# A change to a kernel

A Trainium2 kernel in Tile. Each change is traced through the code before it is run; then its result is given, and at the end why.

## The inputs

From the reference program:

~~~python
D_MODEL = 1024
BATCH = 1
SEQ = 512
DEPTH = 1
D_MIX = 2 * D_MODEL
D_CONV = D_MIX // 2
D_LRU = D_MIX - D_CONV
CONV_GROUPS = 8
LRU_HEADS = 8
LRU_HEAD_DIM = D_LRU // LRU_HEADS
CONV_KERNEL = 31
SHORT_CONV = 4
LRU_C = 8.0
D_IN = 3 * D_CONV + 2 * D_LRU
EPS = 1e-6
N_META = 16
GRID_W = 64
Q_BLOCK = 128
ROPE_THETA = 10000.0
MLA_HEADS = 4
Q_LORA = 256
KV_LORA = 128
NOPE_DIM = 128
ROPE_DIM = 64
V_DIM = 128
QK_DIM = NOPE_DIM + ROPE_DIM
GQA_HEADS = 4
GQA_KV_HEADS = 2
GQA_DIM = 128
AXIAL_HALF = GQA_DIM // 2
MLA_WIDTH = MLA_HEADS * V_DIM
GQA_WIDTH = GQA_HEADS * GQA_DIM
MIX_WIDTH = MLA_WIDTH + GQA_WIDTH
IN_SPLITS = (Q_LORA, KV_LORA, ROPE_DIM, GQA_HEADS * GQA_DIM, GQA_KV_HEADS * GQA_DIM, GQA_KV_HEADS * GQA_DIM)
IN_COLS = sum(IN_SPLITS)
IN_OFFSETS = tuple(int(o) for o in np.cumsum(IN_SPLITS)[:-1])
N_EXPERTS = 32
TOP_K = 4
D_FF = D_MODEL
SWIGLU_LIMIT = 7.0
SWIGLU_ALPHA = 1.702
RMS_EPS = 1e-6
LN_EPS = 1e-5
DEEPNORM_ALPHA = (2.0 * DEPTH) ** 0.25
def setup_inputs(seed=0):
    out = dict(first_inputs(seed))
    for name, value in second_inputs(seed + 1).items():
        if name != "x":
            out[name + "_2"] = value
    return out
def setup_inputs(seed=0):
    import zlib
    import numpy as np
    out = dict(_drawn_inputs(seed))
    spreads = {}
    factors = {'dw_b': 4.444,
     'cln_b': 6.888,
     'pw2_b': 3.803,
     'br': 8.0,
     'bi': 4.67,
     'g_q_a_2': 4.67,
     'g_q_gqa_2': 5.606,
     'g_k_gqa_2': 5.089,
     'b_router_2': 3.538,
     'b_gate_up_2': 8.0,
     'b_down_2': 6.41,
     'ln2_b_2': 2.853}
    for name, (base, spread) in spreads.items():
        noise = np.random.default_rng([zlib.crc32(name.encode()), seed]).standard_normal(out[name].shape)
        drawn = base * np.exp(spread * noise) if base else spread * noise
        out[name] = __import__('jax').numpy.asarray(drawn.astype(out[name].dtype))
    for name, factor in factors.items():
        out[name] = (out[name] * factor).astype(out[name].dtype)
    return out
~~~

## The kernel

This version passes the check below. Parts that the changes do not touch are left out, as marked.

~~~python
from contextlib import ExitStack
import numpy as np
import concourse.bass as bass
import concourse.tile as tile
from concourse import mybir
from concourse._compat import with_exitstack
F32 = mybir.dt.float32
F32R = mybir.dt.float32r
BF16 = mybir.dt.bfloat16
I32 = mybir.dt.int32
AF = mybir.ActivationFunctionType
OP = mybir.AluOpType
# ... lines 13 to 17 left out
NK = S + NM
HK = NK // 2
# ... lines 20 to 30 left out
STATIC = 1
PAIRS = (3, 9)
SMALL = (1, 2, 4, 6, 8, 10, 12, 14, 16, 18, 20, 22, 24, 26, 27, 28, 29, 30, 31)
TINY = (1, 4, 10)
DR_V, DR_LX, DR_G, DR_S, DR_0 = 8, 2, 1, 6, 3
def _tables():
# ... lines 37 to 56 left out
    sq[:, 2] = (p[:, None] < p[None, :])
    sq[:, 3] = p[None, :] + f(BIG)
    sq[:, 4, 0] = p
    sq[:, 4, 1:33] = np.arange(32)[None, :]
    sq[:, 4, 33:65] = (p[:, None] % 32 == np.arange(32)[None, :])
    sq[:, 4, 65] = p % 32
    sq[:, 4, 66:70] = (p[:, None] // 32 == np.arange(4)[None, :])
    assert NE - 1 in SMALL and NE - 1 not in TINY
    moe = np.zeros((128, 72 + NE), f)
# ... lines 66 to 72 stand in the diff
    moe[:, 66] = least[p % NE]
    moe[:, 67:67 + NE] = least
    moe[:64, 68 + NE] = moe[64:, 70 + NE] = 1.0
    return {"t_rope": np.ascontiguousarray(rope.astype(f)), "t_sq": sq, "t_moe": moe}
class Weights:
    def __init__(self, nc, pools, slots):
# ... lines 79 to 85 stand in the diff
    def ready(self):
        return self.raw and self.raw[0][-1] == self.used
    def issue(self):
        if not self.todo:
            return
        loads, split, n, pieces, at = self.todo.pop(0)
        pool, tag = slot = self.slots.pop(0)
        t = pool.tile([128, 2048], F32, tag=tag, name="wraw", bufs=1)
        for view, src in loads:
            self.nc.sync.dma_start(out=view(t), in_=src() if callable(src) else src)
        self.raw.append((t, split, n, pieces, slot, at))
        self.raw.sort(key=lambda r: r[-1])
    def prefetch(self):
        while self.slots and self.todo:
            self.issue()
    def split(self):
        t, s, n, pieces, slot, _ = self.raw.pop(0)
        self.used += 1
        if not s:
            self.part.append((t, slot))
            return
        raw = (t, slot)
        if s != "both":
            self.slots.append(slot)
        pool, tag = slot = self.parts.pop(0)
        self.parts.append(slot)
        hi = pool.tile([128, 2048], F32R, tag=tag + "h", name="whi", bufs=1)
        lo = pool.tile([128, 2048], F32R, tag=tag + "l", name="wlo", bufs=1)
        self.part.append((hi, lo, *raw) if s == "both" else (hi, lo))
        def piece(i):
            c = slice(n * i // pieces, n * (i + 1) // pieces)
            self.nc.scalar.copy(out=hi[:, c], in_=t[:, c])
            self.nc.vector.tensor_tensor(out=lo[:, c], in0=t[:, c], in1=hi[:, c].bitcast(F32), op=OP.subtract)
            if i == pieces - 1 and s != "both":
                self.issue()
# ... lines 121 to 128 stand in the diff
    def beyond(self, n):
        while self.ready() and len(self.part) < n:
            if self.raw[0][1] and sum(not isinstance(u[1], tuple) for u in self.part) > 1:
                break
            self.split()
    def get(self, ahead=1):
        self.ahead(1 + ahead)
        return self.part.pop(0)
@with_exitstack
def block_kernel(ctx, tc, A, out, dbg=None, upto=99):
# ... lines 139 to 151 left out
    def psa(name="pa", shape=(128, 512)):
        return ps[0].tile(list(shape), F32, tag="a", name=name, bufs=ps[1])
    def pss(name="pss"):
        return ps[0].tile([128, 2, 512], F32, tag="s", name=name, bufs=ps[2])
    def warm(n, r):
        o = psa("warm")
        for i in range(n):
            pe.matmul(o, r[:, 0:128], r[:, 0:512], start=True, stop=True)
    def mm3(o, l, r, first, last):
        (lh, ll), (rh, rl) = l, r
        pe.matmul(o, lh, rh, start=first, stop=False)
        pe.matmul(o, lh, rl, start=False, stop=False)
        pe.matmul(o, ll, rh, start=False, stop=last)
    def split(pl, src, shape, tag, bufs=None, hi_engine=None):
        hi = pl.tile(shape, F32R, tag=tag + "h", name=tag + "h", bufs=bufs)
        lo = pl.tile(shape, F32R, tag=tag + "l", name=tag + "l", bufs=bufs)
        split_to(hi, lo, src)
        return hi, lo
    def split_to(hi, lo, src):
        act.copy(out=hi, in_=src)
        dve.tensor_tensor(out=lo, in0=src, in1=hi.bitcast(F32), op=OP.subtract)
    def bcast(v, pl, tag, bufs=None):
        t = pl.tile([128, D], F32, tag=tag, name=tag, bufs=bufs)
# ... lines 175 to 177 left out
    W = Weights(nc, wp, [(wp, f"wraw{i}") for i in range(RAW)])
    def flat(t):
# ... lines 180 to 182 left out
    def kn(k, n):
        return lambda t: t[:, :k * n].rearrange("p (k n) -> p k n", k=k)
    mod_w, w_in, w_out = A["mod_w"][0], A["w_in"][0], A["w_out"][0]
    def add_cols(w, c0, n=256):
        W.add((kn(8, n), w[:, c0:c0 + n].rearrange("(k p) n -> p k n", p=128)), n=8 * n)
    for c in range(8):
        nh = 2 if c == 0 else 1
        W.add(*[(lambda t, q_=q_, a=a, m=8 // nh: k8(t)[:, m * a:m * a + m, 128 * q_:128 * q_ + 128],
                 w_in[1024 // nh * a:1024 // nh * (a + 1), 1024 * q_ + 128 * c:1024 * q_ + 128 * c + 128]
                 .rearrange("(k p) n -> p k n", p=128)) for a in range(nh) for q_ in range(2)], pieces=nh)
    def add_gates(i):
        W.add(*[(lambda t, q_=q_: t[:, 256 * q_:256 * q_ + 256].rearrange("p (h e) -> p h e", h=2),
                 A[w][0, 2 * i:2 * i + 2].rearrange("h p e -> p h e")) for q_, w in enumerate(("wr", "wi"))], split=False)
# ... lines 196 to 201 left out
    for i in range(4):
        add_cols(A["pw2_w"][0], 256 * i)
        W.add((kn(2, 1024), mod_w[256 * i:256 * i + 256, 2048:3072].rearrange("(k p) n -> p k n", p=128)), split=False)
    for i in range(8):
        W.add((kn(2, 1024), w_out[256 * i:256 * i + 256, :].rearrange("(k p) n -> p k n", p=128)))
# ... lines 207 to 219 left out
    W.add((kn(1, 1024), w_kvb.rearrange("(k p) n -> p k n", p=128)), n=1024)
    b_gu, b_dn = A["b_gate_up_2"][0], A["b_down_2"][0]
    for hf in range(2):
        for g in (1, 0):
            W.add((kn(4, 512), w_o[512 * g:512 * g + 512, 512 * hf:512 * hf + 512]
                   .rearrange("(k p) n -> p k n", p=128)))
        if hf == 0:
            W.add(*[(lambda t, q_=q_: t[32 * q_:32 * q_ + 32, 0:D].rearrange("e (g n) -> e g n", g=2),
                     b_gu.rearrange("e (g c n) -> e g c n", g=2, c=2)[:, :, q_ // 2, :]) for q_ in range(4)],
                  *[(lambda t, q_=q_: t[32 * q_:32 * q_ + 32, D:D + 512], b_dn[:, 512 * (q_ // 2):512 * (q_ // 2) + 512])
                    for q_ in range(4)], split=False)
# ... lines 231 to 237 stand in the diff
    PLACES = [(p, k) for p, its_ in enumerate(PASSES) for k in range(len(its_))]
    PASS_OF = [p for p, _ in PLACES]
    def units(b):
# ... lines 241 to 254 stand in the diff
            add_unit(p, dn, u, of)
    FIRST = lambda e: (w_gu[0], w_dn[0])
    for p, dn, u in units(0):
        add_unit(p, dn, u, FIRST)
    for u in range(4):
        add_unit(0, True, u, FIRST, 8)
    stA, pX, st = ExitStack(), ExitStack(), ExitStack()
    pB = st.enter_context(tc.tile_pool(name="pB", bufs=1))
# ... lines 263 to 272 left out
    for k in range(8):
# ... lines 274 to 277 left out
        mod_u.append(t)
# ... lines 279 to 283 left out
    def row_load(i, r0, src):
        t = R3 if i == 3 else R[:, i, :]
        pool.dma_start(out=t[r0:r0 + src.shape[0], :], in_=src)
# ... lines 287 to 293 left out
    W.prefetch()
# ... lines 295 to 308 left out
    def columns(i):
        pt = psa("ptr")
        pe.transpose(pt[:, 0:128], R3 if i == 3 else R[:, i, :], ident)
        act.copy(out=C[:, i, :], in_=pt[:, 0:128])
# ... lines 313 to 329 left out
    ptc = psa("ptc")
# ... lines 331 to 343 left out
    for k in range(8):
        pt = psa("ptx")
        for i in range(4):
            pe.transpose(pt[:, 128 * i:128 * i + 128], xt[i][:, 128 * k:128 * k + 128], ident)
        act.copy(out=nT[:, k, :], in_=pt)
    for i in range(3):
        columns(i)
    for q_ in range(4):
        mod_add(7, 512 * q_, 512 * q_ + 512)
    W.ahead(1)
    for hf in range(2):
        pm = pss("pm")
# ... lines 356 to 366 left out
    hl = pB.tile([128, 8, S], F32R, tag="hl", name="hl")
# ... lines 368 to 372 left out
    for k in range(8):
        split_to(hh[:, k, :], hl[:, k, :], nT[:, k, :])
# ... lines 375 to 383 left out
    pY = stY.enter_context(tc.tile_pool(name="pY", bufs=1, side="right"))
    pA = stA.enter_context(tc.tile_pool(name="pA", bufs=1))
# ... lines 386 to 417 left out
    acc = pY.tile([128, 8, NK], F32, tag="acc", name="acc")[:, :, 0:S]
# ... lines 419 to 426 left out
    VV = 13
# ... lines 428 to 432 left out
    def add_up(c):
        summed.append(c)
        if len(summed) == 2:
            pool.tensor_tensor(out=csum, in0=acc[:, summed[0], :], in1=acc[:, c, :], op=OP.add)
        elif len(summed) > 2:
            pool.tensor_tensor(out=csum, in0=csum, in1=acc[:, c, :], op=OP.add)
    def conv31(c):
        v, st_ = vt[c], {}
        np_ = 30 if c in POOL_CONV else POOL_TAPS.get(c, 0)
        def start():
            st_["o"] = acc[:, c, :] if np_ == 30 else pss("pc")[:, 0, :]
            act.activation(out=st_["o"], in_=v[:, 30:30 + S], func=AF.Identity, scale=dw_col(30, c),
                           bias=dw_b[:, c:c + 1])
        def tap(j):
            dve.scalar_tensor_tensor(out=acc[:, c, :] if j == 29 and not np_ else st_["o"], in0=v[:, j:j + S],
                                     scalar=dw_col(j, c), in1=st_["o"], op0=OP.mult, op1=OP.add)
        def pool_tap(j):
            pr_ = spare[1][:, 2 * S:3 * S].bitcast(F32) if j or np_ == 30 else acc[:, c, :]
# ... lines 451 to 512 left out
    def gate_weights():
        t, slot = W.get(0)
# ... lines 515 to 519 left out
    def lru_gates(p):
        wri = gw.pop(0)
        for c in (2 * p, 2 * p + 1):
# ... lines 523 to 525 left out
            ix = ixs[c] = vv("ixs")[:, 0:S]
# ... lines 527 to 548 left out
    def gate_acc(i):
        wg, slot = W.get(0)
# ... lines 551 to 600 left out
        for q_ in range(2):
# ... lines 602 to 613 left out
    cl = pB.tile([128, 8, S], F32R, tag="hl", name="cl")
    for c in range(8):
        split_to(ch[:, c, :], cl[:, c, :], acc[:, c, :])
    yc = pY.tile([128, 8, NK], F32, tag="acc", name="yc")[:, :, 0:S]
    def yparts(u):
        ys = []
        for n in (2 * u, 2 * u + 1):
            src = yc[:, n, :] if n < 8 else ylru[:, n - 8, :]
            ys.append([pA.tile([128, S + 32], F32R, tag="vv", name="yb", bufs=VV)[:, 0:S] for _ in range(2)])
# ... lines 623 to 656 left out
    x2 = pB.tile([128, 4, D], F32, tag="hl", name="x2")
# ... lines 658 to 660 left out
        for q_ in range(2):
# ... lines 662 to 701 left out
    for slot in extra:
# ... lines 703 to 706 left out
    hT = [pY.tile([128, 8, NK], F32R, tag=t, name=n) for t, n in (("acc", "hTh"), ("ylru", "hTl"))]
# ... lines 708 to 719 left out
        for q_ in range(2):
# ... lines 721 to 736 left out
    def h_T(i):
        for a in range(2):
            pt = psa("pth")
# ... lines 740 to 742 left out
    def meta_T():
        pt = psa("pthm")
# ... lines 745 to 772 left out
    scr = pB.tile([128, 8, S], F32, tag="hl", name="scr").rearrange("p a b -> p (a b)")
# ... lines 774 to 814 left out
        for q_ in range(2):
# ... lines 816 to 829 left out
    def normed(zc, c0):
        o = pss("pbc")
        for i in range(5):
            m = 128 if i < 4 else NM
            f0 = 128 * i
            while f0 < 128 * i + m:
                f1 = min(128 * i + m, HK if f0 < HK else NK)
                q_ = f0 // HK
# ... lines 838 to 945 left out
        live = []
# ... lines 947 to 979 left out
        for q_ in range(2):
            mm3(pk[:, q_, 0:HK], [t[:, 256 * hd:256 * hd + 128] for t in wkv],
                [t[:, HK * q_:HK * q_ + HK] for t in kvn[0]], True, True)
        kn_[hd] = [pG.tile([128, NK], F32R, tag=f"kgp{hd % 2}{t}", name="kn") for t in "hl"]
# ... lines 984 to 986 left out
    def scores(hd, i):
        if hd >= 4:
            parts, sc = [(qgp[hd - 4], kgp[(hd - 4) // 2], 0, 128)], hd - 2
        else:
            b0 = 64 * (hd % 2)
            parts, sc = [(qn_[hd], kn_[hd], 0, 128), (qr[hd // 2], kr[0], b0, b0 + 64)], 1
        s_ = pss("psc")
        for q_ in range(2):
# ... lines 995 to 1012 left out
    def probs_T(hd, kt):
        m = 128 if kt < 4 else NM
        pt = psa("ptp")
# ... lines 1016 to 1032 left out
            osp.extend(pB.tile([128, 8, S], F32R, tag=t, name=n) for t, n in (("hl", "osh"), ("hh", "osl")))
# ... lines 1034 to 1045 left out
    def g_first(pair):
        if pair == 0:
# ... lines 1048 to 1050 left out
            pPs.append(st1.enter_context(tc.tile_pool(name="pP", bufs=1, side="right")))
# ... lines 1052 to 1067 left out
    sums = psa("sums")
# ... lines 1069 to 1073 left out
    staggered(vgs[3:] + [g_ahead()] + latent + [steps[x] for x in "K0 K1 Q0 Q1 Q2 Q3 A0 A1 F0 F1 S0 V1 S1 V2 S2 S3".split()])
# ... lines 1075 to 1077 left out
    for s_, hd in enumerate(heads):
        for kt in range(5):
# ... lines 1080 to 1089 left out
            pend.append((hd, kt))
            if ended:
                weighed(ended.pop())
            if len(pend) > LAG:
                values(*pend[0])
                if pend.pop(0)[1] == 4:
                    ended.append(heads[s_ - (kt < LAG)])
# ... lines 1097 to 1104 left out
    def o_scales():
        pso = psa("pso")
# ... lines 1107 to 1116 left out
    pK = ctx.enter_context(tc.tile_pool(name="pK", bufs=1, side="right"))
# ... lines 1118 to 1127 left out
    W.parts.insert(0, (pK, "wpart2"))
    W.slots += [(pK, f"wraw{RAW + i}") for i in range(RAWK)]
    W.prefetch()
    l1b = bcast(A["ln1_b_2"], pC, "l1b")
    xg2 = [pK.tile([128, D], F32, name=f"xg{i}") for i in range(2)]
    moe = pK.tile([128, 72 + NE], F32, name="moe")
    sp.dma_start(out=moe, in_=A["t_moe"])
    bias_p = pK.tile([128, D + 512], F32R, name="bias_p")
    def biases():
        t, slot = W.get(0)
# ... lines 1138 to 1141 left out
        for r in (32, 96):
            dve.tensor_tensor(out=bias_p[r:r + 32], in0=t[r:r + 32], in1=bias_p[r:r + 32].bitcast(F32), op=OP.subtract)
        W.release(slot)
    def add_bias(o, se, g, b=bias_p):
        for c in range(2):
            r = slice(64 * c, 64 * c + 64)
            pe.matmul(o[c], se[r], b[r, 512 * g:512 * g + 512], start=True, stop=False)
# ... lines 1149 to 1151 left out
    selr = pK.tile([128, NE], F32R, name="selr")
    act.copy(out=selr, in_=sq5[:, 4, 33:65])
    aux = pK.tile([128, 5, 4, NE], BF16, name="aux")
    for i in range(4):
        dve.memset(aux[:, 0, i, :], 128.0 * i - S)
    dve.tensor_copy(out=aux[:, 1], in_=sq5[:, 4, 0:1].unsqueeze(2).to_broadcast([128, 4, NE]))
# ... lines 1158 to 1161 left out
    def router_terms():
        p_ = pss("prt")[:, 0, :]
        for k in range(8):
            pe.matmul(p_[:, 0:NE], l1bc[:, k:k + 1].to_broadcast([128, 128]), rw[:, k, :], start=(k == 0), stop=(k == 7))
        dve.tensor_tensor(out=rw, in0=rw, in1=l1gc.unsqueeze(2).to_broadcast([128, 8, NE]), op=OP.mult)
# ... lines 1167 to 1191 left out
    def logits_T(i):
        pt = pss("pth1")
        hT1[i] = xg2[i % 2].rearrange("p (k n) -> p k n", k=8)
        for a in range(2):
            for k in range(4):
                pe.transpose(pt[:, a, 128 * k:128 * k + 128], hr[:, i, 512 * a + 128 * k:512 * a + 128 * k + 128], ident)
        for a in range(2):
            act.copy(out=hT1[i][:, 4 * a:4 * a + 4, :], in_=pt[:, a, :].rearrange("p (k n) -> p k n", k=4))
    plg = {}
    def logits(i):
        plg[i] = psa("plog")
# ... lines 1203 to 1219 left out
    for hf in range(2):
# ... lines 1221 to 1223 left out
        for i in range(4):
            pa, pb = psa("pwa"), psa("pwb")
            for g, p_, w in ((1, pb, wb), (0, pa, wa)):
# ... lines 1227 to 1236 left out
            for g, p_ in ((1, pb), (0, pa)):
# ... lines 1238 to 1243 left out
                if i:
                    top4(i - 1)
                else:
                    W.ahead(1)
            elif i == 1:
                biases()
            elif i == 2:
                W.ahead(1)
# ... lines 1252 to 1257 stand in the diff
    top4(3)
    affine1(3)
    pp_ = psa("ppos")
    for i in range(4):
        for j in range(i + 1):
            pe.matmul(pp_[:, NE * i:NE * i + NE], trib[:, 0 if j == i else 1], sel[:, j, :], start=(j == 0), stop=(j == i))
    for j in range(4):
        pe.matmul(pp_[:, 4 * NE:5 * NE], trib[:, 1], sel[:, j, :], start=(j == 0), stop=(j == 3))
# ... lines 1266 to 1271 left out
    posb = pK.tile([128, 4, NE], F32, name="posb")
    dve.scalar_tensor_tensor(out=posb, in0=sel, scalar=BIG, in1=pp_[:, 0:4 * NE].rearrange("p (i e) -> p i e", i=4),
                             op0=OP.mult, op1=OP.add)
    gs = pC.tile([128, 4], F32, name="gs")
    gf = pK.tile([128, 4, NE], F32, name="gf")
    def gates():
# ... lines 1278 to 1280 left out
        dve.scalar_tensor_tensor(out=gf, in0=gate, scalar=1.0 / ALPHA,
                                 in1=gs.unsqueeze(2).to_broadcast([128, 4, NE]), op0=OP.mult, op1=OP.mult)
    iotab = sq5[:, 3, :]
    nsl = [0]
    def onehot(place, nt=1):
        oh = pK.tile([128, 4, 128], BF16, tag="oh", name="oh", bufs=2)
        if nt > 1:
            w = 128 // nt
            dims = [128, 4, nt, w]
            dve.tensor_tensor(out=oh.rearrange("p i (h n) -> p i h n", h=nt),
                              in0=iotab[:, 0:w].unsqueeze(1).unsqueeze(1).to_broadcast(dims),
                              in1=place.unsqueeze(3).to_broadcast(dims), op=OP.is_equal)
            return oh
        dve.tensor_tensor(out=oh, in0=iotab.unsqueeze(1).to_broadcast([128, 4, 128]),
                          in1=place.to_broadcast([128, 4, 128]), op=OP.is_equal)
        return oh
    def rows_at(oh, cols, c0=0, c1=5):
        pi_ = psa("pidx")
        for i in range(4):
            pe.matmul(pi_[:, c0:c1], oh[:, i, :], cols(i)[:, c0:c1], start=(i == 0), stop=(i == 3))
        pi2 = pK.tile([128, 5], F32, tag="pi2", name="pi2", bufs=4)
        dve.tensor_copy(out=pi2[:, c0:c1], in_=pi_[:, c0:c1])
        return pi2
    def rows_of(pi_, nt=1):
        ix = pK.tile([128, 1], I32, tag="ix", name="ix", bufs=6)
        to = pK.tile([128, 1], F32, tag="tok", name="tok", bufs=2) if nt > 1 else ix
        dve.scalar_tensor_tensor(out=to, in0=pi_[:, 0:1], scalar=float(S), in1=pi_[:, 1:2], op0=OP.add, op1=OP.add)
        back = ix
        if nt > 1:
            dve.tensor_copy(out=ix, in_=to)
            back = pK.tile([128, 1], I32, tag="back", name="back", bufs=6)
        w = 128 // nt
        xg = xg2[nsl[0] % 2][0:w]
        nsl[0] += 1
        pool.indirect_dma_start(out=xg, out_offset=None, in_=h1_d[:, :],
                                in_offset=bass.IndirectOffsetOnAxis(ap=ix[0:w], axis=0),
                                bounds_check=S - 1, oob_is_err=False)
        if nt > 1:
            j = 64 + (nt == 4)
            dve.tensor_scalar(out=back, in0=to, scalar1=float(nt), scalar2=moe[:, j:j + 1], op0=OP.mult, op1=OP.add)
        return back, xg
    def gates_of(pi_):
# ... lines 1323 to 1330 stand in the diff
    Pk = pK.tile([128, NE], F32, name="Pk")
    pcol = pK.tile([128, 2], F32, name="pcol")
    ky = lrep.rearrange("p i e -> p (i e)")
    key, gtr, kc = ky[:, 0:NE], ky[:, NE:2 * NE], ky[:, 2 * NE:2 * NE + 1]
    dve.tensor_copy(out=cnt, in_=pp_[:, 4 * NE:5 * NE])
    dve.tensor_copy(out=pcol[:, 1:2], in_=pp_[:, 5 * NE:5 * NE + 1])
    dve.scalar_tensor_tensor(out=key, in0=cnt, scalar=float(NE), in1=moe[:, 67:67 + NE], op0=OP.mult, op1=OP.subtract)
    dve.scalar_tensor_tensor(out=kc, in0=pcol[:, 1:2], scalar=float(NE), in1=moe[:, 66:67], op0=OP.mult,
                             op1=OP.subtract)
    dve.tensor_scalar(out=gtr, in0=key, scalar1=kc, scalar2=None, op0=OP.is_gt)
    dve.tensor_reduce(out=pcol[:, 0:1], in_=gtr, axis=mybir.AxisListType.X, op=OP.add)
    dve.tensor_scalar(out=Pk, in0=moe[:, 0:NE], scalar1=pcol[:, 0:1], scalar2=None, op0=OP.is_equal)
    pp1 = psa("pperm")
    pe.matmul(pp1[:, 0:NE], sq5[0:NE, 4, 65:66].to_broadcast([NE, 128]), Pk[0:NE], start=True, stop=True)
    pe.matmul(pp1[:, NE:2 * NE], pcol[0:NE, 1:2].to_broadcast([NE, 128]), Pk[0:NE], start=True, stop=True)
# ... lines 1346 to 1352 left out
    dump("posb", posb)
# ... lines 1354 to 1359 left out
    pM = stM.enter_context(tc.tile_pool(name="pM2", bufs=1))
    SIG7 = float(1.0 / (1.0 + np.exp(-1.702 * 7.0)))
    def pick(onehot_e, kt):
# ... lines 1363 to 1368 left out
        dve.tensor_tensor(out=t, in0=posb, in1=onehot_e.unsqueeze(1).to_broadcast([128, 4, NE]), op=OP.mult)
        dve.tensor_reduce(out=pl2, in_=t, axis=mybir.AxisListType.X, op=OP.add)
        dve.tensor_scalar(out=pl2, in0=pl2, scalar1=kt, scalar2=None, op0=OP.subtract)
        dve.tensor_tensor(out=tb, in0=aux.rearrange("p c i e -> p (c i) e"),
                          in1=onehot_e.unsqueeze(1).to_broadcast([128, 20, NE]), op=OP.mult)
        dve.tensor_reduce(out=cf, in_=tb, axis=mybir.AxisListType.X, op=OP.add)
        dve.tensor_copy(out=cx.rearrange("p c i -> p (c i)"), in_=cf)
        return pl2.unsqueeze(2), lambda i: cx[:, :, i]
    def transposed_rows(xg):
        w = xg.shape[0]
        pt = psa("pxt")
        for k in range(8):
            pe.transpose(pt[:, w * k:w * k + w], xg[:, 128 * k:128 * k + 128], ident[0:w, 0:w])
        return pt[:, 0:8 * w].rearrange("p (k n) -> p k n", k=8)
    def transposed(xg, a, pt):
        for k in range(4):
            pe.transpose(pt[:, 128 * k:128 * k + 128], xg[:, 512 * a + 128 * k:512 * a + 128 * k + 128], ident)
        return slice(4 * a, 4 * a + 4), pt.rearrange("p (k n) -> p k n", k=4)
    def swiglu(pg, ac, a=2):
# ... lines 1388 to 1394 left out
        dve.scalar_tensor_tensor(out=ac.rearrange("p (a n) -> p a n", a=a), in0=sg, scalar=SIG7, in1=lp,
                                 op0=OP.min, op1=OP.mult)
    def scatter(y, ix, nt=1):
        dst = acc_d[:, :] if nt == 1 else acc_d[:, :].rearrange("s (h n) -> (s h) n", h=nt)
        pool.indirect_dma_start(out=dst, out_offset=bass.IndirectOffsetOnAxis(ap=ix, axis=0),
                                in_=y, in_offset=None, bounds_check=nt * S - 1, oob_is_err=False, compute_op=OP.add)
    def act_T(ac, c, k=2, pairs=True):
        pt = psa("pat")
        for j in range(k):
            c0 = 128 * k * c
            src = ac[:, c0 + j:c0 + 256:2] if pairs else ac[:, c0 + 128 * j:c0 + 128 * j + 128]
            pe.transpose(pt[:, 128 * j:128 * j + 128], src, ident)
        return pt[:, 0:128 * k].rearrange("p (k n) -> p k n", k=k)
    def into(parts, k, src):
        split_to(*[t[:, k, :] for t in parts], src)
    def order():
        wk = pM.tile([128, 1024], F32, tag="y", name="wk")
        Pb, pT = wk[:, 288:416], wk[:, 512:768]
        pt = pss("pord")[:, 0, :]
        pe.transpose(pt[:, 0:128], posb.rearrange("p i e -> p (i e)"), ident)
        pe.transpose(pt[:, 128:256], gf.rearrange("p i e -> p (i e)"), ident)
        yield
        act.copy(out=pT, in_=pt[:, 0:256])
        dve.tensor_tensor(out=Pb.rearrange("p (i e) -> p i e", i=4), in0=Pk.unsqueeze(1).to_broadcast([128, 4, NE]),
                          in1=sq5[:, 4, 66:70].unsqueeze(2).to_broadcast([128, 4, NE]), op=OP.mult)
        dve.tensor_copy(out=selr, in_=Pk)
        yield
        pp2 = psa("pperm")
        for j in range(2):
            pe.matmul(pp2[:, 128 + 128 * j:256 + 128 * j], pT[:, 128 * j:128 * j + 128], Pb, start=True, stop=True)
        dve.tensor_copy(out=posb.rearrange("p i e -> p (i e)"), in_=pp2[:, 128:256])
        pg = pp2[:, 256:384].rearrange("p (i e) -> p i e", i=4)
        dve.tensor_copy(out=aux[:, 2], in_=pg)
        dve.tensor_tensor(out=gf, in0=pg, in1=aux[:, 2], op=OP.subtract)
        dve.tensor_copy(out=aux[:, 3], in_=gf)
        dve.tensor_tensor(out=gf, in0=gf, in1=aux[:, 3], op=OP.subtract)
        dve.tensor_copy(out=aux[:, 4], in_=gf)
# ... lines 1432 to 1436 left out
    def further():
        one = ones[:, 0:NE]
        xy = pM.tile([128, 256], F32, tag="yt", name="xy")
        xw, xrow = [xy[:, 128 * i:128 * i + n * NX].rearrange("p (k n) -> p k n", k=n) for i, n in enumerate((4, 3))]
        nx, inc, off, rest = xw[:, 0], xw[:, 1], xw[:, 2], xw[:, 3]
        dve.tensor_tensor(out=rest, in0=cnt, in1=moe[:, NE:2 * NE], op=OP.subtract)
# ... lines 1443 to 1446 left out
        dve.tensor_tensor(out=off, in0=inc, in1=nx, op=OP.subtract)
        yield
        xi = pM.tile([128, 2, NX, NE], BF16, tag="xi", name="xi")
        kk_ = sq5[:, 4, 1:1 + NX].unsqueeze(2).to_broadcast([128, NX, NE])
        def ebc(a):
            return a.unsqueeze(1).to_broadcast([128, NX, NE])
# ... lines 1453 to 1469 left out
        dve.scalar_tensor_tensor(out=off, in0=off, scalar=128.0, in1=moe[:, NE:2 * NE], op0=OP.mult, op1=OP.subtract)
# ... lines 1471 to 1474 left out
        dve.scalar_tensor_tensor(out=xs4[:, 3], in0=sq5[:, 4, 1:1 + NX], scalar=128.0, in1=xs4[:, 2], op0=OP.mult,
                                 op1=OP.subtract)
        dve.tensor_scalar(out=xs4[:, 3], in0=xs4[:, 3], scalar1=-8 * 128.0, scalar2=None, op0=OP.add)
        dve.tensor_tensor(out=xs4[:, 3], in0=xs4[:, 3], in1=xs4[:, 0], op=OP.mult)
        dve.tensor_scalar(out=xs4[:, 3], in0=xs4[:, 3], scalar1=8 * 128.0, scalar2=None, op0=OP.add)
        yield
        dve.tensor_copy(out=xt_i[:, 0:NX], in_=xrow[0:1, 2])
        dve.tensor_copy(out=xt_i[:, NX:NX + 1], in_=inc[0:1, NE - 1:NE])
        dve.tensor_copy(out=xrow[:, 0], in_=xs4[:, 1])
        dve.tensor_copy(out=xrow[:, 1], in_=xs4[:, 3])
        pool.dma_start(out=x_d, in_=xrow)
        pool.dma_start(out=xi_d, in_=xt_i[:, 0:NX])
    its = {}
# ... lines 1488 to 1494 stand in the diff
        if k:
            pl2 = pM.tile([128, 4], F32, tag="pl2", name="pl2", bufs=2)
            dve.tensor_scalar(out=pl2, in0=posb[:, :, p], scalar1=128.0, scalar2=None, op0=OP.subtract)
            pl = pl2.unsqueeze(2)
        its[n] = {"oh": onehot(pl, small(n) or 1), "cols": lambda i: aux[:, :, i, p], "se": selr[:, p:p + 1].to_broadcast([128, 128]),
                  "acc": {}, "ac": {}, "pa": {}, "parts": {}}
    def selectors(n):
        se, p, m = pM.tile([128, 160], F32R, tag="se", name="se", bufs=2), PASS_OF[n], moe[:, 67 + NE:72 + NE]
        m, w = (m[:, 1:4:2], 64) if small(n) == 2 else (m, 32)
        k = m.shape[1]
        dve.tensor_scalar(out=se[:, 0:k * w].rearrange("p (k w) -> p k w", k=k), in0=m.unsqueeze(2).to_broadcast([128, k, w]),
                          scalar1=Pk[:, p:p + 1], scalar2=None, op0=OP.mult)
        its[n]["se"] = [se[:, 0:128]] if k == 2 else [se[:, 32:160], se[:, 0:128]]
    def fetch(n):
        it = its[n]
        it["pi"] = rows_at(it["oh"], it["cols"], 0, 5)
    def gather(n):
        it = its[n]
        it["ix"], it["xg"] = rows_of(it["pi"], small(n) or 1)
        if n == NI - 1:
            it["tk"] = pK.tile([128, 4], F32, name="tk")
            for i in range(4):
                dve.scalar_tensor_tensor(out=it["tk"][:, i:i + 1], in0=it["pi"][:, 0:1], scalar=S - 128 * i + BIG,
                                         in1=it["pi"][:, 1:2], op0=OP.add, op1=OP.add)
        it["gt"] = gates_of(it["pi"])
    def late_gates(n):
        it = its[n]
        it["gt"] = gates_of(rows_at(it["oh"], it["cols"], 2, 5))
    def xpose(n):
        it = its[n]
# ... lines 1525 to 1532 stand in the diff
        it = its[n]
        if small(n):
            xp = pM.tile([128, 8, 128 // small(n)], F32, tag="xTh" if small(n) == 2 else "xTs", name="xTs")
            act.copy(out=xp, in_=it["pt"])
            for g in range(2):
                for k in range(8):
                    it["parts"][g, k] = xp[:, k]
            return
        xp = x_tile()
        for pt in it["pt"]:
            into(xp, *pt)
        for g in range(2):
            for k in range(8):
                it["parts"][g, k] = [t[:, k, :] for t in xp]
    def glu(n, g):
        it = its[n]
        if small(n):
            n_ = 1024 // small(n)
            tag = "ac" if PLACES[n][1] == 0 else "acs"
            it["ac"][0] = pM.tile([128, n_], F32, tag=tag, name="ac", bufs=2 - PLACES[n][1])
            swiglu(it["acc"][0], it["ac"][0], 2)
            return
        it["ac"][g] = pM.tile([128, 512], F32, tag="ac", name="ac", bufs=2)
        swiglu(it["acc"][g], it["ac"][g])
    def at_T(n, c):
        it = its[n]
        if small(n) and c % 2:
            return
        if small(n):
            it["pa"][c] = act_T(it["ac"][0], c // 2, 4 // small(n), paired(PASS_OF[n]))
        else:
            it["pa"][c] = act_T(it["ac"][c // 2], c % 2, 2, paired(PASS_OF[n]))
    def at_parts(n, c):
        it = its[n]
        if small(n):
            if c == 0:
                if n == NI - 1:
                    it["at"] = pM.tile([128, 8, 128], F32, tag="xTl", name="ats")[:, 0:4]
                elif PLACES[n][1]:
                    it["at"] = pM.tile([128, 2, 128], F32, tag="ats", name="ats")
                else:
                    it["at"] = pM.tile([128, 4, 128], F32, tag="ath", name="ats")
            if c % 2 == 0:
                k, w = 4 // small(n), 128 // small(n)
                k0 = c // 2 * k
                act.copy(out=it["at"][:, k0:k0 + k, :], in_=it["pa"].pop(c))
                for r in range(4):
                    it["parts"][2, 2 * c + r] = it["at"][:, k0 + r % k, w * (r // k):w * (r // k) + w]
            return
        if c == 0:
            it["at"] = [pM.tile([128, 8, 128], F32R, tag=t, name=t) for t in ("ath", "atl")]
        at, to = it["at"], 2 * c
        into(at, slice(to, to + 2), it["pa"].pop(c))
        for j in range(2):
            it["parts"][2, 2 * c + j] = [t[:, to + j, :] for t in at]
    def finish(n):
        it = its.pop(n)
        y = pM.tile([128, 256], F32, tag="yt", name="y") if PLACES[n][1] else pM.tile([128, D], F32, tag="y", name="y")
        if small(n):
            c = slice(0, 1024 // small(n))
            act.activation(out=y[:, c], in_=it["acc"][2][:, 0], func=AF.Copy, scale=it["gt"])
            scatter(y[:, c], it["ix"], small(n))
            return
        act.activation(out=y.rearrange("p (a n) -> p a n", a=2), in_=it["acc"][2], func=AF.Copy, scale=it["gt"])
        scatter(y, it["ix"])
    def small_products(n, dn, u, w, half):
        it, (t, slot), nt = its[n], w[-2:], small(n)
        w_, n_ = 128 // nt, 1024 // nt
        if u == 0:
            a = pss("pg")[:, :, 0:n_]
            it["acc"][2 if dn else 0] = a
        a = it["acc"][2 if dn else 0]
        def cols(g):
            return [a[w_ * c:w_ * c + w_, 0 if dn else g, :] for c in range(nt)]
        if u == 0:
            for g in ((2,) if dn else (0, 1)):
                for j, se in enumerate(it["se"]):
                    pe.matmul(a[:, 0 if dn else g, :], se, bias_p[:, 512 * g + n_ * j:512 * g + n_ * j + n_],
                              start=j == 0, stop=False)
        for k in range(2):
            l = it["parts"][2, 2 * u + k] if dn else it["parts"][0, u]
            for c, o in enumerate(cols(k)):
                c0 = 1024 * k + n_ * c
# ... lines 1616 to 1622 stand in the diff
            return small_products(n, dn, u, w, half)
        wh, wl = w[:2]
        if u == 0:
            for g in ((2,) if dn else (0, 1)):
                it["acc"][g] = pss("pg")
                add_bias([it["acc"][g][:, c, :] for c in range(2)], it["se"], g)
        if not dn:
            sh, sl_ = it["parts"][0, u]
            for j, (l, r) in enumerate(((sh, wh), (sl_, wh), (sh, wl))):
                for c in range(4):
                    pe.matmul(it["acc"][c // 2][:, c % 2, :], l, r[:, 512 * c:512 * c + 512], start=False,
# ... lines 1634 to 1637 left out
        for k in range(2):
            sh, sl_ = it["parts"][2, 2 * u + k]
            last = u == 3 and k == 1
            for l, r, end in ((sh, wh, False), (sh, wl, False), (sl_, wh, last)):
                for c in range(2):
                    c0 = 1024 * k + 512 * c
                    pe.matmul(it["acc"][2][:, c, :], l, r[:, c0:c0 + 512], start=False, stop=end)
            if k == 0:
                half()
    def beside(b):
        before, midst = {j: [] for j in range(13)}, {j: [] for j in range(13)}
        this = PASSES[b] if b < NE else []
        last = PASSES[b - 1] if b else []
        for n in reversed(last):
            for c in range(4):
                midst[(0, 0, 2, 2)[c]].append((at_T, n, c))
                before[(1, 1, 3, 3)[c]].append((at_parts, n, c))
        if b == NE - 1:
            n = NI - 1
            midst[9] += [(at_T, n, c) for c in (0, 2)]
            before[10] += [(at_parts, n, c) for c in (0, 2)]
        if b == NE:
            midst, before = [{j: [] for j in range(13)} for _ in range(2)]
        if b > 1:
            before[0] += [(finish, n) for n in PASSES[b - 2]]
        for j, ns in ((6 if b < NE else 8, last), (10 if b else 7, PASSES[b + 1] if b + 1 < NE else [])):
            before[j] += [(selectors, n) for n in ns if small(n)]
        for n in reversed(this):
            before[8].append((glu, n, 0))
            if not small(n):
# ... lines 1668 to 1679 stand in the diff
                    before[2 + j].append((place, n))
                    midst[2 + j].append((fetch, n))
                if b == 1:
                    midst[1].append((fetch, n))
                before[4 + j].append((gather, n))
                midst[9 + j].append((xpose, n))
                before[10 + j].append((xparts, n))
            if b + 2 < NE:
                n = PASSES[b + 2][0]
                before[10].append((place, n))
                midst[11].append((fetch, n))
        return before, midst
# ... lines 1692 to 1696 left out
    def of(e, known={}):
        if e < STATIC:
# ... lines 1699 to 1702 left out
    def further_tiles():
        at_slot, slots = W.slots[0], W.slots[1:]
        total = nc.values_load(xt_i[0:1, NX:NX + 1], min_val=0, max_val=NX)
        msch.close()
        with tc.For_i(0, total, 1) as it:
            with tc.manual_schedule():
# ... lines 1709 to 1715 left out
                dn = w_dn[bass.ds(er, 1)].rearrange("a k n -> (a k) n")
# ... lines 1717 to 1719 left out
                pi_ = rows_at(onehot(place_), cols_)
                (ix, xg), gt = rows_of(pi_), gates_of(pi_)
                oer = pM.tile([128, 1], F32, tag="oel", name="oel")
                dve.tensor_scalar(out=oer, in0=sq5[:, 4, 65:66], scalar1=xr[:, 2:3], scalar2=None, op0=OP.is_equal)
                se = oer.to_broadcast([128, 128])
                xT = pM.tile([128, 8, 128], F32R, tag="xTh", name="xTf").bitcast(F32)
                for a in range(2):
                    k, src_ = transposed(xg, a, psa("pxt"))
# ... lines 1728 to 1731 left out
                for g, (w, src) in enumerate(((gu[:, 0:D], xT), (gu[:, D:], xT), (dn, aT))):
                    p_ = [psa("pg") for _ in range(2)]
                    add_bias(p_, se, g, bias_p.bitcast(F32))
                    for q_ in range(4):
                        wpool, tag = slots[nl % len(slots)]
                        nl += 1
                        t = wpool.tile([128, 2, 1024], F32, tag=tag, name="wl", bufs=1)
                        sp.dma_start(out=t, in_=rows2(w[256 * q_:256 * q_ + 256, :], g == 2))
                        for k in range(2):
                            for c in range(2):
                                pe.matmul(p_[c], src[:, 2 * q_ + k, :], t[:, k, 512 * c:512 * c + 512],
                                          start=False, stop=(q_ == 3 and k == 1))
                    if g < 2:
                        ac = pM.tile([128, 512], F32, tag="ac", name="ac", bufs=2)
                        for c in range(2):
                            swiglu(p_[c].unsqueeze(1), ac[:, 256 * c:256 * c + 256], 1)
                        for c in range(2):
                            act.copy(out=aT[:, 4 * g + 2 * c:4 * g + 2 * c + 2, :], in_=act_T(ac, c))
                    else:
                        for c in range(2):
                            act.activation(out=y[:, 512 * c:512 * c + 512], in_=p_[c], func=AF.Copy, scale=gt)
                scatter(y, ix)
# ... lines 1754 to 1761 stand in the diff
    for b in range(2, NE + 1):
        add_block(b, of)
    ordering, lists = order(), further()
# ... lines 1765 to 1772 stand in the diff
            j += 8 * (b == NE)
            last = b == NE and u == 3
            if last:
                keep = [slot for slot in W.slots if slot[0] is not pM][:4]
                for slot in keep:
                    W.slots.remove(slot)
                oT = keep[1][0].tile([128, 16, 128], F32R, tag=keep[1][1], name="oT", bufs=1)
                for i in range(4):
                    dve.tensor_scalar(out=oT[:, i, :], in0=iotab, scalar1=its[NI - 1]["tk"][:, i:i + 1], scalar2=None,
# ... lines 1782 to 1787 left out
                for k, v in enumerate((A["ln2_g_2"], A["ln2_b_2"])):
                    sp.dma_start(out=l2[:, k, :], in_=bass.AP(tensor=v.tensor, offset=v.offset, ap=[[0, 128], [1, D]]))
            run(before[j])
            if b == NE and u == 0:
                run([(finish, n) for n in PASSES[NE - 2]])
            if last:
# ... lines 1794 to 1798 left out
            if len(PASSES[p]) > 1:
                n0, n1 = PASSES[p]
                products(n0, dn, u, w, lambda: None)
                run(midst[j])
                products(n1, dn, u, w, lambda: None)
            else:
                products(PASSES[p][0], dn, u, w, lambda: run(midst[j]))
# ... lines 1806 to 1813 left out
        if b == 0:
            run(before[8])
    it = its.pop(NI - 1)
    ys = [t.rearrange("p a n -> p (a n)")[:, 0:512] for t in x_tile()]
    act.activation(out=ys[0], in_=it["acc"][2][:, 0, :], func=AF.Copy, scale=it["gt"])
    dve.scalar_tensor_tensor(out=ys[1], in0=it["acc"][2][:, 0, :], scalar=it["gt"], in1=ys[0].bitcast(F32),
                             op0=OP.mult, op1=OP.subtract)
    sums_, late_ = [], []
    for i in range(4):
        if i == 1:
            o = [psa("po") for c in range(2)]
        else:
            t = pss("po")
# ... lines 1827 to 1833 left out
        sums_.append(o)
    for i in range(4):
        mv = pK.tile([128, 4], F32, name=f"mv{i}")
# ... lines 1837 to 1845 left out
        for c in range(2):
# ... lines 1847 to 1852 left out
            else:
                dve.scalar_tensor_tensor(out=t, in0=sums_[i][c], scalar=mean, in1=g, op0=OP.subtract, op1=OP.mult)
                dve.scalar_tensor_tensor(out=t, in0=t, scalar=rstd, in1=b, op0=OP.mult, op1=OP.add)
            late_.append((out[0, 128 * i:128 * i + 128, sl_], t))
# ... lines 1857 to 1868 left out
def kernel(**inputs):
# ... lines 1870 to 1877 left out
    outs = [nc.dram_tensor(f"out_{i}", s, mybir.dt.from_np(np.dtype(d)), kind="ExternalOutput").ap()
            for i, (s, d) in enumerate(_OUTS)]
# ... lines 1880 to 1883 left out
~~~

## The check

Each version is built for the chip and then run in the instruction-level simulator with its race detector on. The run must end, and the outputs must be finite and agree with the reference within bounds. A version can fail by a data race, a semaphore race, a deadlock, NaN or inf, wrong values, a read of memory that it has not written, or a refusal by the build. The simulator fills memory that was never written with NaN and refuses most reads of bytes that still belong to an earlier tile. Tile gives a tile its slot at its first write; tiles of one tag take their slots in the order in which the code first writes them, while other ready work may be reordered; a deadlock over slots is found when the kernel is built. The race detector takes semaphore waits and drains, with what follows from them, as order. Queue order serves between TensorE's matmuls and transposes, except in the row-tile case below; on another engine it does not order a compute instruction's write after an earlier compute instruction's read, whatever the distance. It also counts as data races, when nothing orders them, two engines on one PSUM bank and 32-partition quadrant, reads included; two matmuls from different row tiles of one tiling mode into one bank and quadrant; and two Pool instructions in which different Q7 cores both read or both write the same 16 partitions, the cores being counted from each operand's start partition. A wait on an engine's compute instruction covers its earlier compute instructions. Most reads of SBUF or PSUM bytes last written under another tensor's name are refused, padding included.

## Change 1, to the kernel above

~~~diff
--- before.py
+++ after.py
@@ -66,7 +66,7 @@
     large = [q_ for q_ in range(STATIC, NE) if q_ not in PAIRS and q_ not in SMALL]
     for r, q_ in enumerate([*PAIRS, *large, *[q_ for q_ in SMALL if q_ not in TINY], *TINY, *range(STATIC)]):
         moe[:, q_] = r
-        moe[:, 32 + q_] = 160 if q_ in PAIRS else 32 if q_ in TINY else 64 if q_ in SMALL else 128
+        moe[:, 32 + q_] = 160 if q_ in PAIRS else 32 if q_ in TINY else 64 if q_ in SMALL else 96 if q_ < STATIC else 128
     moe[:, 64] = p // 64
     moe[:, 65] = p // 32
     least = np.arange(NE) + 131072.0 * (np.arange(NE) < STATIC)
@@ -79,7 +79,7 @@
         self.nc, self.slots = nc, list(slots)
         self.parts = [(pools, f"wpart{i}") for i in range(2)]
         self.todo, self.raw, self.part = [], [], []
-        self.last, self.used = 0, 0
+        self.last, self.used, self.lent = 0, 0, []
     def add(self, *loads, split=True, n=2048, pieces=1, late=0):
         self.todo.append((loads, split, n, pieces, self.last + late))
         self.last += 1
@@ -121,8 +121,13 @@
         piece(0)
         self.rest = [lambda i=i: piece(i) for i in range(1, pieces)]
     def release(self, slot):
-        self.slots.append(slot)
-        self.issue()
+        if slot not in self.lent:
+            self.slots.append(slot)
+            self.issue()
+    def lend(self):
+        self.lent = [(pool, tag + x) for pool, tag in self.parts for x in "hl"]
+        self.slots += self.lent
+        self.prefetch()
     def ahead(self, n):
         while len(self.part) < n and self.ready():
             self.split()
@@ -231,7 +236,7 @@
     w_gu, w_dn = A["w_gate_up_2"][0], A["w_down_2"][0]
     PASSES, ni = [], 0
     for p in range(NE):
-        k = 1 + (p in PAIRS)
+        k = 1 + (p in PAIRS or p < STATIC)
         PASSES.append(list(range(ni, ni + k)))
         ni += k
     NI = ni
@@ -241,14 +246,14 @@
         return ([(b, False, u) for u in range(8)] if b < NE else []) + \
             ([(b - 1, True, u) for u in range(4)] if b else [])
     def paired(p):
-        return p not in PAIRS and p not in TINY
+        return p not in PAIRS and p not in TINY and p >= STATIC
     def rows2(w, pairs):
         return w.rearrange("(p k) n -> p k n" if pairs else "(k p) n -> p k n", p=128)
     def add_unit(p, dn, u, of, late=0):
         def src():
             w = of(p)[dn]
             return rows2(w[256 * u:256 * u + 256, :], paired(p)) if dn else w[128 * u:128 * u + 128, :]
-        W.add((kn(2, 1024) if dn else flat, src), split="both" if p in PAIRS else p not in SMALL,
+        W.add((kn(2, 1024) if dn else flat, src), split="both" if p in PAIRS else p not in SMALL and p >= STATIC,
               late=late)
     def add_block(b, of):
         for p, dn, u in units(b):
@@ -1252,6 +1257,7 @@
                 next(terms)
             elif i == 3:
                 next(terms)
+    W.lend()
     logits_T(3)
     norm1(3)
     logits(3)
@@ -1323,8 +1329,14 @@
         gt = pK.tile([128, 1], F32, tag="gt", name="gt", bufs=6)
         dve.scalar_tensor_tensor(out=gt, in0=pi_[:, 2:3], scalar=pi_[:, 3:4], in1=pi_[:, 4:5], op0=OP.add, op1=OP.add)
         return gt
-    oh_ = onehot(posb[:, :, 0:1])
-    first = rows_of(rows_at(oh_, lambda i: aux[:, :, i, 0], 0, 2))
+    first = []
+    for nt, p0 in ((2, 0), (4, 64)):
+        pl = posb[:, :, 0:1]
+        if p0:
+            pl = pK.tile([128, 4], F32, name="pl1").unsqueeze(2)
+            dve.tensor_scalar(out=pl, in0=posb[:, :, 0:1], scalar1=float(p0), scalar2=None, op0=OP.subtract)
+        oh_ = onehot(pl, nt)
+        first.append((oh_, *rows_of(rows_at(oh_, lambda i: aux[:, :, i, 0], 0, 2), nt)))
     cnt = pK.tile([128, NE], F32, name="cnt")
     pmr = pK.tile([128, NE], F32, name="pmr")
     pm_i = pK.tile([1, NE], I32, name="pm_i")
@@ -1488,7 +1500,7 @@
     def small(n):
         if PASS_OF[n] in TINY or PLACES[n][1]:
             return 4
-        return 2 if PASS_OF[n] in SMALL else 0
+        return 2 if PASS_OF[n] in SMALL or PASS_OF[n] < STATIC else 0
     def place(n):
         p, k = PLACES[n]
         pl = posb[:, :, p:p + 1]
@@ -1525,8 +1537,7 @@
         if small(n):
             it["pt"] = transposed_rows(it["xg"])
         else:
-            pt = pss("pxt") if n == 0 else None
-            it["pt"] = [transposed(it["xg"], a, pt[:, a, :] if n == 0 else psa("pxt")) for a in range(2)]
+            it["pt"] = [transposed(it["xg"], a, psa("pxt")) for a in range(2)]
     def x_tile():
         return [pM.tile([128, 8, 128], F32R, tag=t, name=t) for t in ("xTh", "xTl")]
     def xparts(n):
@@ -1616,7 +1627,8 @@
                 pe.matmul(o, l, t[:, c0:c0 + n_], start=False, stop=u == 3 and k == 1 if dn else u == 7)
             if k == 0:
                 half()
-        W.release(slot)
+        if n == PASSES[PASS_OF[n]][-1]:
+            W.release(slot)
     def products(n, dn, u, w, half):
         it = its[n]
         if small(n):
@@ -1668,12 +1680,15 @@
                 before[9 if b else 8].append((glu, n, 1))
         nxt = PASSES[b + 1] if b + 1 < NE else []
         if b == 0:
-            before[4].append((place, 1))
-            midst[4].append((fetch, 1))
-            before[5] += [(gather, 1), (late_gates, 0)]
-            before[8].append((place, 2))
-            midst[7].append((xpose, 1))
-            before[8].append((xparts, 1))
+            n1, n2 = PASSES[1][0], PASSES[2][0]
+            before[4].append((place, n1))
+            midst[4].append((fetch, n1))
+            before[5].append((gather, n1))
+            before[6].append((late_gates, 0))
+            before[7].append((late_gates, 1))
+            before[8].append((place, n2))
+            midst[7].append((xpose, n1))
+            before[8].append((xparts, n1))
         else:
             for j, n in enumerate(nxt):
                 if j:
@@ -1754,8 +1769,10 @@
         msch.enter_context(tc.manual_schedule())
     W.slots += [(pM, f"wraw{RAW + RAWK + i}") for i in range(RAWX)]
     W.prefetch()
-    its[0] = {"oh": oh_, "cols": lambda i: aux[:, :, i, 0], "ix": first[0], "xg": first[1],
-              "se": selr[:, 0:1].to_broadcast([128, 128]), "acc": {}, "ac": {}, "pa": {}, "parts": {}}
+    for n, (oh_, ix, xg) in enumerate(first):
+        its[n] = {"oh": oh_, "cols": lambda i: aux[:, :, i, 0], "ix": ix, "xg": xg, "acc": {}, "ac": {}, "pa": {},
+                  "parts": {}}
+        selectors(n)
     for p, dn, u in units(1):
         if not dn:
             add_unit(p, dn, u, of, -4)
@@ -1765,8 +1782,9 @@
     next(ordering)
     W.ahead(3)
     warm(12, bias_p)
-    xpose(0)
-    xparts(0)
+    for n in PASSES[0]:
+        xpose(n)
+        xparts(n)
     for b in range(NE + 1):
         before, midst = beside(b)
         for j, (p, dn, u) in enumerate(units(b)):
~~~

### Trace

**Step 1. The hunks in order.**
- Table: `moe[:, 32 + q_]`, the capacity of a pass, becomes 96 for `q_ < STATIC`.
- `Weights`: `self.lent`; `release` ignores lent slots; `lend` adds the tags `wpart*h`/`wpart*l` as raw slots.
- `PASSES`: pass 0 now has two entries, so PASSES[0] = [0, 1], PASSES[1] = [2], PASSES[2] = [3], PASSES[3] = [4, 5].
- `paired`, `add_unit`: pass 0 is unpaired and unsplit.
- `W.lend()` after the `w_o` loop.
- `first`: two one-hot tiles (tag "oh"), two `ix`, two gathers into `xg2[0]`, `xg2[1]`, and a new tile `pl1`.
- `small`: pass 0 gives 2 (n=0) and 4 (n=1).
- `xpose`: the large case uses `psa` only.
- `small_products`: the slot is released by the pass's last entry only.
- `beside(0)`: new indices; `late_gates` for 0 at 6 and for 1 at 7.
- `its[0]`, `its[1]` and `selectors`; `xpose`/`xparts` for both.

**Step 2. Capacity and placement.** n=0 covers 128/2 = 64 tokens and n=1 covers 128/4 = 32, together 96, which is the table entry. The second one-hot subtracts `float(p0)` = 64 from `posb[:, :, 0:1]`, so positions 64..95 match `iotab[:, 0:32]`. The row index `ix*nt + moe[:, 64 + (nt == 4)]` uses p // 64 or p // 32, as `scatter` with nt expects. Whether more overflow tiles fit `NX` lies in left-out lines. The numbers agree.

**Step 3. Lent slots.** At `W.lend()` `W.parts` has three entries (`wpart2` was inserted), so six raw slots arise. Could a later split want `wpart*h` while a lent raw tile is unread? Passes 0, 1 and 2 are unsplit (pass 0 by the new term, 1 and 2 in SMALL). The first pass that splits is 3, a PAIRS pass. The lent slots go to whatever heads `todo`, which is what is left there of pass 0's units, read by the end of block 1. `if slot not in self.lent` keeps them from being lent again. If RAW + RAWK already covers most of the twelve units, some lent slots are left for later units; those constants are left out. The printed lines show no cycle here.

**Step 4. Release with two entries.** `if n == PASSES[PASS_OF[n]][-1]` releases after n1. In `products` the order is n0, `run(midst[j])`, n1, so the release comes once, after both readers. For single-entry passes the test is always true. This closes.

**Step 5. `selectors` and the tag "se", bufs=2.** Allocations: n=0, n=1 before the loop; n=2 at block 0, j=7; n=0, n=1 again at block 1, j=6; n=3 at j=10. The third allocation needs the first tile's last read, the bias matmul at block 0, u=0, emitted well before j=7. The fifth takes n=2's tile, read at block 1, u=0. The sixth takes the second tile of n=0, read at block 1, j=8. Every reader precedes the reuse.

**Step 6. `xg2` and `pl1`.** The gathers take `xg2[0][0:64]` and `xg2[1][0:32]`. `gather(2)` at j=5 takes `xg2[0]`, whose transposes in `xpose(0)` are emitted before the loop. `pl1` is written by the `tensor_scalar` before `onehot` reads it. `posb` and `pl1` are fp32 SBUF operands on VectorE from partition 0, which is legal.

**Step 7. The tag "oh", bufs=2.** The allocation is `pK.tile([128, 4, 128], BF16, tag="oh", name="oh", bufs=2)`, unchanged by the diff. The sequence by hand:
- `first`, nt=2: tile 1, slot A. Read by `rows_at(..., 0, 2)`, and kept in `its[0]["oh"]`.
- `first`, nt=4: tile 2, slot B. Read likewise, and kept in `its[1]["oh"]`.
- Block 0, j=4, `before[4].append((place, n1))`: `place(2)` calls `onehot`, which is tile 3.
- Block 0, j=4, `midst[4].append((fetch, n1))`: matmuls read tile 3.
- Block 0, j=6, `before[6].append((late_gates, 0))`: `rows_at(it["oh"], it["cols"], 2, 5)` reads tile 1.
- Block 0, j=7, `late_gates(1)`: reads tile 2.

Question: is either slot free when tile 3 is first written? Tile 1's last reader is at j=6 and tile 2's at j=7, both emitted after tile 3's write at j=4. So neither is free. In the old code only tile 1 came before the loop, `place(1)` at j=4 was tile 2, `late_gates` of 0 ran at j=5, and the third tile came at j=8. The old order fitted two buffers; the new one needs three.

**Step 8. Can reordering free a slot?** Suppose the scheduler pulled `late_gates(0)` ahead of `place(2)`. Its matmuls write `pi_ = psa("pidx")`, tag "a". `fetch(2)` also allocates `psa("pidx")`, earlier in the code. Tiles of one tag are first written in code order, so the `late_gates(0)` tile can be written only after `fetch(2)`'s. `fetch(2)`'s matmul needs tile 3, tile 3 needs a release of tile 1 or 2, and each release needs a `late_gates` matmul. The cycle holds on every order. With `manual_schedule` entered the order is the program's, and the block is plainer still: VectorE stops at the `is_equal` write of `oh`, and TensorE stops at `fetch(2)` in front of the matmuls that would free the slot.

**Step 9. Could an earlier reader release it?** A release depends on all accessors of the tile. `its[0]["oh"]` and `its[1]["oh"]` are the very `oh_` objects from `first`, and the `late_gates` calls for 0 and 1 occur only in `beside(0)` at 6 and 7. Nothing printed re-creates them. Units of block 0 are j=0..7, so `before[4]`, `before[6]` and `before[7]` run in that order. The finding stands.

**Step 10. Remaining places.** The glu tags "ac"/"acs", "xTh"/"xTs" and "ath"/"ats" separate the two entries of pass 0 as for PAIRS. `xpose` for large entries now always uses `psa`, consistent since n=0 is small. Nothing there comes earlier.

**Step 11. Weighing.** The certain fault is the third one-hot tile in a two-slot tag, written before the last readers of the first two. It is a slot cycle that the build would meet while scheduling, before any value is simulated. The left-out slot counts (RAW, NX, PSUM bufs) carry lesser doubt. The forecast is a deadlock over the "oh" slots.

Verdict before the run: it deadlocks (chance of passing: 4 in 100).

### Result

The version deadlocked.

~~~text
DeadlockException: Deadlock detected!
Tile oh_5947 (needed by I-5948, InstTensorTensor from kernel.py::1296) is waiting for a slot of tag 'oh' (without tag= or offset=, a tile's tag is its name) of pool 'pK' (bufs=2); all of that tag's slots are held by oh_5747, oh_5767.
Tile wraw_6170 (needed by I-6171, InstDMACopy from kernel.py::95) is waiting for a slot of tag 'wraw7' of pool 'pK' (bufs=1); all of that tag's slots are held by wraw_5227.
If the tiles on a line above must be live at the same time, raise bufs= for their tag or give some of them another tag.
  line 1898, in kernel: with tile.TileContext(nc) as tc:
~~~

## Trying a fix

Step 7 found this: `oh_5747` and `oh_5767` are the two one-hots of `first`, and `oh_5947` is the third, from `place(n1)`. The `wraw_6170` line likely follows from the stalled products. The readers must precede `place`; `order` writes `posb` and `aux[:, 2]` to `aux[:, 4]` in one stage.

~~~diff
--- before.py
+++ after.py
@@ -1682,9 +1682,7 @@
         if b == 0:
             n1, n2 = PASSES[1][0], PASSES[2][0]
-            before[4].append((place, n1))
+            before[4] += [(late_gates, 0), (late_gates, 1), (place, n1)]
             midst[4].append((fetch, n1))
             before[5].append((gather, n1))
-            before[6].append((late_gates, 0))
-            before[7].append((late_gates, 1))
             before[8].append((place, n2))
             midst[7].append((xpose, n1))
~~~

Both `late_gates` matmul groups now read their one-hots before `place(2)` and `place(3)` take those slots, so two buffers suffice and no space is added. `place` at 4 already needs the permuted `posb`, whose stage also writes the gate columns. The remaining doubt is the second line, on `wraw7`: with the left-out slot counts, the lent weight slots might hide another cycle. Otherwise values should be unchanged. Chance of passing: 77 in 100.

The patched version passed the check.

The run confirms that with both `late_gates` calls ahead of `place(n1)` two slots serve, and that the `wraw7` line was no second fault, since no weight line was touched; the patched version was not run on a chip. It cures the slot cycle. The sentence "The readers must precede `place`" asks for more than two slots need: by the printed order, `late_gates` of 0 ahead of `place(n1)` frees the slot for the third tile, and `late_gates` of 1, left at 7, would still come before the fourth tile at 8. That smaller move was not run. The patch gives up having the third one-hot and its `fetch` ahead of the late readers. That one stage of `order` has run by `before[4]` was inferred from `place`, the calls being left out.

## Why change 1 failed

The rule that decides the case is that a slot of a tag returns only after all accessors of its tile, a late reader included. It comes from the Tile rules, and the message shows it at work.

Before the change one one-hot tile preceded the blocks. The second came at 4, `late_gates` of 0 ran at 5, and the third tile came at 8, so two slots were enough. After it two tiles precede the blocks and the third is written at 4, while their last readers stand at 6 and 7.

On a chip. The build stops while the instructions are being ordered, so no program exists and nothing reaches a chip.

The trace in hindsight. The forecast was right, by the right cause. Steps 7 and 8 decided it, and their places 4, 6, 7 and the old 5 and 8 agree with the code, as does the "se" order in step 5.

Step 8's "the order is the program's" under `manual_schedule` rests on behaviour that no printed line shows, but the tag "a" argument does not need it. Steps 2 and 3 left NX and RAW open; the patched version keeps those lines and passes, so they do not fail there. Step 3 did not foresee the `wraw7` line, which went away with the one-hot cycle.

To carry over. When a change makes one more tile of a tag before a loop and keeps it for a late reader, list that tag's first writes and last accesses against `bufs`: each tile beyond the count needs the tile whose slot it takes to have its last access before its own first write. A last access that stands later in the code can serve only if nothing, such as another tag's slot order, keeps it from being scheduled first.
